# A change to a kernel

A Trainium2 kernel in raw Bass. Each change is traced through the code before it is run; then its result is given, and at the end why.

## The inputs

From the reference program:

~~~python
D_MODEL = 2048
BATCH = 1
SEQ = 256
DEPTH = 1
MEM_LEN = 256
EPS = 1e-6
SG_CHUNK = 128
SG_GROUPS = 8
SG_WIDTH = D_MODEL // 2
SG_GROUP_DIM = SG_WIDTH // SG_GROUPS
GLA_HEADS = 4
GLA_DK = D_MODEL // 2
GLA_DV = D_MODEL
GLA_HEAD_K = GLA_DK // GLA_HEADS
GLA_HEAD_V = GLA_DV // GLA_HEADS
GLA_GATE_RANK = 16
GLA_TAU = 16.0
GLA_CHUNK = 64
GLA_LOG_DECAY_MIN = -1.0
XA_HEADS = 4
XA_HEAD_DIM = 128
XA_WIDTH = XA_HEADS * XA_HEAD_DIM
D_FF = 5632
CONV_WIDTH = 3
IN_SPLITS = (2 * SG_WIDTH, GLA_DK, GLA_DK, GLA_DV, GLA_DV, GLA_GATE_RANK, D_MODEL, D_MODEL)
N_IN = 2 * SG_WIDTH + 2 * GLA_DK + 2 * GLA_DV + GLA_GATE_RANK + 2 * D_MODEL
CHUNK = 64
D_MIX = D_MODEL
ATTN_WIDTH = D_MIX // 2
SSD_WIDTH = D_MIX - ATTN_WIDTH
ATTN_HEAD_DIM = 128
ATTN_Q_HEADS = ATTN_WIDTH // ATTN_HEAD_DIM
ATTN_KV_HEADS = 2
ROPE_THETA = 500000.0
ROPE_PARTIAL_DIV = 4
IDX_HEADS = 16
IDX_HEAD_DIM = 64
IDX_TOPK_MAX = 256
Q_BLOCK = 128
SSD_HEAD_DIM = 64
SSD_HEADS = SSD_WIDTH // SSD_HEAD_DIM
def setup_inputs(seed=0):
    out = dict(first_inputs(seed))
    for name, value in second_inputs(seed + 1).items():
        if name != "x":
            out[name + "_2"] = value
    return out
def setup_inputs(seed=0):
    import zlib
    import numpy as np
    out = dict(_drawn_inputs(seed))
    spreads = {}
    factors = {'conv_b_2': 8.0, 'd_skip_2': 8.0, 'ssd_norm_w_2': 3.147, 'ln_b_2': 5.571, 'sg_ln_b': 2.875}
    for name, (base, spread) in spreads.items():
        noise = np.random.default_rng([zlib.crc32(name.encode()), seed]).standard_normal(out[name].shape)
        drawn = base * np.exp(spread * noise) if base else spread * noise
        out[name] = __import__('jax').numpy.asarray(drawn.astype(out[name].dtype))
    for name, factor in factors.items():
        out[name] = (out[name] * factor).astype(out[name].dtype)
    return out
~~~

## The kernel

This version passes the check below. Parts that the changes do not touch are left out, as marked.

~~~python
import numpy as np
import concourse.bass as bass
from concourse import mybir
F = mybir.dt.float32
R = mybir.dt.float32r
ALU = mybir.AluOpType
ACT = mybir.ActivationFunctionType
AX = mybir.AxisListType
SEQ = 256
D = 2048
KC = D // 128
FF = 5632
# ... lines 13 to 51 left out
class Group:
    def __init__(self, name, w, kcs, cols, kind, x, chunk=4, k_off=0, k_first=0, seven=()):
        self.name, self.w, self.kcs, self.cols, self.kind, self.x = name, w, kcs, cols, kind, x
        self.chunk, self.k_off, self.k_first, self.seven = chunk, k_off, k_first, seven
        self.width = sum(c for _, c in cols)
class Unit:
    def __init__(self, n, gi, ui, k, nk, g):
        self.n, self.gi, self.ui, self.k, self.nk, self.g = n, gi, ui, k, nk, g
        self.last = (ui + 1) * g.chunk >= g.kcs
# ... lines 61 to 65 left out
class Chain:
    def __init__(self, sem):
        self.sem, self.n = sem, 0
    def add(self, ins):
        ins.then_inc(self.sem, 1)
        self.n += 1
        return self.n
# ... lines 73 to 75 left out
def groups_of(I):
    w_in, w2, up, down = I["w_in"][0], I["w_in_2"][0], I["ffn_w_up"][0], I["ffn_w_down"][0]
    out = []
    def add(*a, **k):
        out.append(Group(*a, **k))
    for i in range(2):
        add("vs%d" % i, w_in, KC, [(1024 + 512 * i, 512)], "tok", "h1")
    for i in range(4):
        add("u%d" % i, w_in, KC, [(256 * i, 256)], "feat", "h1", chunk=8)
    for i in range(4):
        add("ma%d" % i, w_in, KC, [(8208 + 512 * i, 512)], "tok", "h1")
    for i in range(4):
        add("pa%d" % i, I["w_proj_a"][0], 8, [(512 * i, 512)], "tok", "ya")
    add("glr", w_in, KC, [(8192, 32), (8192, 32), (8192, 32), (8192, 16)], "thin", "h1", chunk=16)
    for i in range(4):
# ... lines 91 to 98 stand in the diff
        add("mb%d" % i, w_in, KC, [(10256 + 512 * i, 512)], "tok", "h1")
    for i in range(4):
        add("pb%d" % i, I["w_proj_b"][0], KC, [(512 * i, 512)], "tok", "yb")
    for i in range(4):
        add("wo%d" % i, I["w_out"][0], KC, [(512 * i, 512)], "tok", "mg")
    for i in range(2):
        add("xk%d" % i, I["xa_wk"][0], KC, [(256 * i, 256)], "feat", "mem", chunk=8)
    for i in range(2):
        add("xq%d" % i, I["xa_wq"][0], KC, [(256 * i, 256)], "feat", "h2", chunk=8)
    add("xv", I["xa_wv"][0], KC, [(0, 512)], "tok", "mem")
    for i in range(4):
        add("xo%d" % i, I["xa_wo"][0], 4, [(512 * i, 512)], "tok", "ox")
    for half in range(2):
        for i in range(HF // 2):
            c0 = half * HF * 128 + 256 * i
            if half == i == 0:
                add("uf0", up, KC, [(0, 256), (FF, 256)], "tok", "h3")
                continue
            add("ug%d_%d" % (half, i), up, KC, [(c0, 256)], "feat", "h3", chunk=8)
            add("uu%d_%d" % (half, i), up, KC, [(FF + c0, 256)], "feat", "h3", chunk=8)
        for i in range(2 - half):
            add("dw%d%d" % (half, i), down, HF, [(1024 * i, 1024)], "wide", "ac", chunk=2, k_off=half * HF, seven=SEVEN)
        for i in range(2, 4) if half else ():
            add("dn1%d" % i, down, HF, [(512 * i, 512)], "tok", "ac", k_off=half * HF)
    add("qi0", w2, KC, [(2560, 512)], "tok", "h4")
    add("kiw", w2, KC, [(3584, 80), (6704, 48)], "thin", "h4", chunk=16)
    add("qi1", w2, KC, [(3072, 512)], "tok", "h4")
    add("kv", w2, KC, [(1024, 512)], "tok", "h4")
    for i in range(8):
        add("xb%d" % i, w2, KC, [(4688 + 256 * i, 256)], "feat", "h4", chunk=8)
    for i in range(2):
        add("q2%d" % i, w2, KC, [(512 * i, 512)], "tok", "h4")
    for i in range(2):
        add("zs%d" % i, w2, KC, [(3664 + 512 * i, 512)], "tok", "h4")
    for i in range(4):
        add("za%d" % i, w2, KC, [(1536 + 256 * i, 256)], "feat", "h4", chunk=8, k_first=8 * (i == 3))
    for i in range(4):
        add("w2%d" % i, I["w_out_2"][0], KC, [(512 * i, 512)], "tok", "mix", k_first=8 * (i == 0))
    return out
def units_of(groups):
    units = []
    for gi, g in enumerate(groups):
        for ui, k in enumerate(list(range(g.k_first, g.kcs, g.chunk)) + list(range(0, g.k_first, g.chunk))):
            units.append(Unit(len(units), gi, ui, k, min(g.chunk, g.kcs - k), g))
    return units
BESIDE = {
# ... lines 145 to 148 left out
    ("ma0", 1): ["sg_mix0"], ("ma0", 2): ["sg_mix2"], ("ma1", 2): ["gate_zero"], ("ma2", 0): ["h1_forms0"], ("ma2", 2): ["h1_forms1"], ("ma3", 0): ["h1_forms2"], ("pa1", 0): ["gate_w"], ("q0", 0): ["gate_g"],
    ("q0", 0.5): ["gate2_0"], ("q0", 1): ["gate2_1"], ("q0", 1.5): ["gate2_2"], ("q1", 0): ["gate2_3", "gate_log"],
# ... lines 151 to 157 stand in the diff
    ("mb0", 3): ["gla_turn0"], ("mb1", 0): ["gla_turn4"], ("mb1", 1): ["gla_turn8"], ("mb1", 2): ["gla_turn12"],
    ("pb1", 2): ["mg_turn0"], ("pb2", 2): ["mg_turn1"], ("pb3", 2): ["mg_turn2"], ("wo0", 1): ["mg_turn3"],
# ... lines 160 to 166 left out
    ("dw00", 9): ["dw00_sums"], ("dw01", 9): ["dw01_sums"], ("dw10", 9): ["dw10_sums"],
# ... lines 168 to 188 left out
BANKS = {
    "x_spread": 1, "sg_mix0": 2, "sg_mix2": 2, "mg_turn0": 2, "mg_turn1": 2, "mg_turn2": 2, "mg_turn3": 2,
    "gate2_0": 1, "gate2_1": 1, "gate2_2": 1, "gate2_3": 1, "gla_scores0": 2, "gla_scores2": 2,
    "gla_out0": 2, "gla_out1": 2, "gla_out2": 2, "gla_out3": 2,
# ... lines 193 to 199 stand in the diff
    "ssd_spread0": 2, "ssd_spread1": 2, "ssd_spread2": 2, "ssd_spread3": 2,
    "ssd_y0": 1, "ssd_y1": 1, "ssd_y2": 1, "ssd_y3": 1, "at_scores0": 4, "at_scores1": 4, "at_turn0": 2, "at_turn1": 4,
# ... lines 202 to 212 left out
PAIRS = {"h1": (5, 1, 3), "ac": SEVEN}
UNIT_BY_UNIT = ("xk0", "xk1", "xq0", "xq1", "za3")
def build(nc, I, cst_d, out_d):
# ... lines 216 to 220 left out
    def tile(name, kb, shape, dt=F):
        t = nc.alloc_sbuf_tensor_at(name, shape, dt, offset=BASE + int(kb * KB))
        return t[:, :] if len(shape) == 2 else t[:, :, :]
# ... lines 224 to 226 left out
    RAW, SPL, XT, A, B, C, G, DD, M, K0 = 0, 24, 72, 104, 120, 128, 148, 164, 180, 196
# ... lines 228 to 231 left out
    uf_parts = tile("uf_h", A + 4, [128, 2048], R), tile("uf_l", B, [128, 2048], R)
    qf_parts = tile("qf_h", G, [128, 2048], R), tile("qf_l", G + 22, [128, 2048], R)
    end_parts = tile("end_h", A, [128, 2048], R), tile("end_l", A + 8, [128, 2048], R)
    xt = tile("xt", XT, [128, 2 * KC, 256], R)
# ... lines 236 to 243 left out
    VT = tile("vt", K0 + 4, [128, V_END])
# ... lines 245 to 259 left out
    xin = tile("xin", DD - 0.0625, [128, KC + KC * SEQ])
    x_ap = tile("x_tok", M, [128, 2, D])
    junk0 = tile("junk0", C, [128, D])
    sgb = tile("sgb", B + 4, [128, 1024])
    vs = tile("vs", A, [128, 2, 1024])
    uT = tile("uT", A + 8, [128, 8, 256])
# ... lines 266 to 268 left out
    yaT = tile("yaT", C, [128, 16, 256], R)
# ... lines 270 to 272 left out
    sig_a = tile("sig_a", M, [128, 2, D])
    qT = tile("qT", A, [128, 8, 256])
    kT = tile("kT", A + 8, [128, 8, 256])
    bT = tile("bT", B, [128, 8, 256])
    E = tile("E", C, [128, 8, 512])
    q23 = tile("q23", C + 16, [128, 8, 128])
# ... lines 279 to 281 left out
    vh = tile("vh", DD, [128, 2, D], R)
    vl = tile("vl", G, [128, 2, D], R)
    og = tile("og", G, [128, 2, D])
    AT = tile("AT", A + 8, [128, 4, 512])
    ATh = tile("AT_h", B, [128, 4, 512], R)
    ATl = tile("AT_l", A + 8, [128, 4, 512], R)
    o_t = tile("o", C, [128, 2, D])
    junk_o = tile("junk_o", C + 16, [128, 512])
    x_sum = tile("x_sum", DD + 4.5, [128, 512])
    x_form = [tile("x_form%d" % i, DD + 6.5 + 2 * i, [128, 512]) for i in range(len(PAIRS["h1"]))]
    h1_form_h = tile("h1_form_h", LOW, [128, 4 * len(PAIRS["h1"]), 128], R)
    h1_form_l = tile("h1_form_l", LOW + 6, [128, 4 * len(PAIRS["h1"]), 128], R)
    ybT = tile("ybT", A, [128, 2, (G - A) * 256], R)
# ... lines 295 to 301 stand in the diff
    mrb = tile("mrb", K0 + 8.75, [128, 256])
    memT = tile("memT", DD, [128, 2 * KC, 256], R)
    memTh, memTl = by_part(memT)
    junkB = tile("junkB", B, [128, D])
    junk_wo = tile("junk_wo", B + 4, [128, 512])
    junk_xo = tile("junk_xo", A, [128, 512])
    junk_dn = tile("junk_dn", C + 16, [128, 512])
    gb = tile("gb", G, [128, D])
    yA = tile("yA", A, [128, 2, D])
    kxT = tile("kxT", G + 8, [128, 4, 256])
    vx = tile("vx", G + 12, [128, 2, 512])
    qxT = tile("qxT", A, [128, 4, 256])
    px = tile("px", A + 4, [128, 8, 256])
    pxT = tile("pxT", B, [128, 8, 256])
    oxh = tile("oxh", A + 12, [128, 4, 256], R)
    oxl = tile("oxl", C + 16, [128, 4, 256], R)
    yM = tile("yM", M, [128, 2, D])
    yA2 = tile("yA2", A, [128, 2, D])
    uft = tile("uft", M, [128, 2, 512])
    ach = tile("ach", G, [128, HF, 256], R)
    acl = tile("acl", G + 22, [128, HF, 256], R)
    cvt = [tile("cv%d" % s, B + 4 * s, [128, 1024]) for s in range(2)]
    upt = [tile("up0", C + 16, [128, 1024]), tile("up1", M + 12, [128, 1024])]
# ... lines 325 to 331 stand in the diff
    for its in (dif, dif_l, dif_h):
        its["dw01"], its["og1"] = its["dw00"], its["og0"]
    part = [tile("part%d" % q, XT + 16 + 2 * q, [128, 512]) for q in range(2)]
    x2_d = nc.dram_tensor("x2_kept", [128, 2, D], F).ap()
    qi = tile("qi", A, [128, 2, 1024])
    qiT = tile("qiT", A + 8, [128, 8, 256])
    kv = tile("kv", B, [128, 2, 512])
    kaT = tile("kaT", B + 4, [128, 2, 256])
    score = tile("score", B + 6, [128, 2, 256])
    amask = tile("amask", C + 16, [128, 2, 256])
    rt = [tile("rt%d" % i, C + 18 + 0.5 * i, [128, 128]) for i in range(4)]
# ... lines 343 to 348 left out
    xb = tile("xb", M, [128, 16, 256])
# ... lines 350 to 352 left out
    cbm = tile("cbm", M, [128, 4, 384])
# ... lines 354 to 358 left out
    sel = tile("sel", M + 8, [48, 16, 128], R)
    ncs, suf = dl1, do1[:, 0:16]
    qa = tile("qa", A, [128, 2, 1024])
    qaT = tile("qaT", A + 8, [128, 8, 256])
    pa = tile("pa", M, [128, 8, 256])
    paT = tile("paT", M + 8, [128, 2, 1024])
    oaT = tile("oaT", A, [128, 8, 256])
# ... lines 366 to 369 left out
    y5 = tile("y5", M, [128, 2, D])
# ... lines 371 to 373 left out
    bst = tile("bst", B, [128, 2, 48])
    forms = {"h1": (h1_form_h, h1_form_l), "ac": (form_h, form_l)}
# ... lines 376 to 380 left out
    operand = {"h1": (xth, xtl), "ya": (yaTh, yaTl), "yb": (ybTh, ybTl), "mg": (xth, xtl), "mem": (memTh, memTl),
# ... lines 382 to 384 left out
    def cell(name, n=1):
        if name not in cells:
            cells[name] = st[:, used[0]:used[0] + n]
            used[0] += n
            assert used[0] <= 256
        return cells[name]
    ps = [[nc.alloc_psum_tensor("ps%d%d" % (s, b), [128, 512], F)[:, :] for b in range(2)] for s in range(2)]
    ms = [nc.alloc_psum_tensor("pm%d" % b, [128, 512], F)[:, :] for b in range(4)]
    def gcols(c0):
        return lambda k: VT[:, c0 + k:c0 + k + 1]
    def sem(name):
        return nc.alloc_semaphore("s_" + name)
    s_raw0 = [sem("raw0_%d" % j) for j in range(8)]
    s_raw = [sem("raw%d" % i) for i in range(3)]
    s_hi, s_lo, s_high, s_used = sem("hi"), sem("lo"), sem("high"), sem("used")
    s_hi_own, s_lo_own = sem("hi_own"), sem("lo_own")
    s_acc, s_accfree = sem("acc"), [sem("accfree%d" % i) for i in range(2)]
    s_full, s_free = [sem("full%d" % b) for b in range(4)], [sem("free%d" % b) for b in range(4)]
    s_even = sem("even")
    s_dve, s_act, s_v2a, s_a2v = sem("dve"), sem("act"), sem("v2a"), sem("a2v")
    s_vec, s_cst, s_rows = sem("vec"), sem("cst"), sem("rows")
    s_x, s_xt = [sem("xin%d" % j) for j in range(5)], [sem("xtok%d" % j) for j in range(4)]
    s_sgw, s_sgln, s_wg2, s_wgz = sem("sgw"), sem("sgln"), sem("wg2"), sem("wgz")
    s_mem, s_memf, s_x2nd = [sem("mem%d" % tb) for tb in range(2)], [sem("memf%d" % j) for j in range(4)], sem("x2nd")
# ... lines 409 to 415 stand in the diff
    s_x2, s_x2r, s_ac = sem("x2"), sem("x2r"), sem("ac")
    s_x3h = sem("x3h")
    s_form = sem("form")
    s_dif, s_difh, s_difl, s_diffree = sem("dif"), sem("difh"), sem("difl"), sem("diffree")
    s_x2out, s_x2in = sem("x2out"), sem("x2in")
    s_ki2, s_qir, s_kvr, s_qar = sem("ki2"), sem("qir"), sem("kvr"), sem("qar")
    s_adt, s_xdt, s_W, s_pa, s_yn, s_mixa = sem("adt"), sem("xdt"), sem("W"), sem("pa"), sem("yn"), sem("mixa")
    s_silu, s_sel = sem("silu"), sem("sel")
    s_half, s_diag = sem("half"), sem("diag")
    s_yo = sem("yo")
# ... lines 426 to 437 left out
    def banks_of(g):
        if g.kind == "wide":
# ... lines 440 to 463 left out
    def evacuated(name, b=1):
        b = 0 if by_name[name].kind == "thin" else b
        return s_accfree[banks_of(by_name[name])[b][0]], read_count[name, b]
# ... lines 467 to 469 left out
    seven = [u.n for u in units if u.ui in u.g.seven]
# ... lines 471 to 512 left out
        elif x in ("h3", "h4"):
# ... lines 514 to 554 left out
    def low_free(n):
        sem, count = parts_free(n)
        return s_used if sem is s_high else sem, count
# ... lines 558 to 572 left out
    def tensor_program(p):
# ... lines 574 to 621 left out
        def gla_scores(h0):
            p.wait_ge(s_ks, 3)
            p.wait_ge(s_qs, 3)
            for h, u in zip((h0, h0 + 1), use["gla_scores%d" % h0]):
                b = room(u)
                for i, (e0, q) in enumerate(((EO[1], qT[:, :, 0:128]), (EO[2], q23), (EO[3], qT[:, :, 128:256]))):
                    for d in range(2):
                        t = mm(b[:, 128 * i:128 * i + 128], E[:, 2 * h + d, e0:e0 + 128], q[:, 2 * h + d, :], d == 0, d == 1)
# ... lines 630 to 636 stand in the diff
                for sb in range(cb + 1):
                    k = slice(128 * (cb + sb), 128 * (cb + sb) + 128)
                    mm(b, ATh[:, h, k], vh[:, sb, c], sb == 0, False)
                    mm(b, ATl[:, h, k], vh[:, sb, c], False, False)
                    t = mm(b, ATh[:, h, k], vl[:, sb, c], False, sb == cb)
# ... lines 642 to 655 left out
        def xa_scores():
            p.wait_ge(*evacuated("xq1"))
# ... lines 658 to 672 left out
        def xa_out():
            for u in use["xa_turn"]:
                p.wait_ge(u.free_sem, u.free)
            for mc in range(2):
                p.wait_ge(*evacuated("xv", mc))
# ... lines 678 to 697 left out
        def uf0_turn():
            for up, u in enumerate(use["uf0_turn"]):
                b = room(u)
                for j in range(2):
                    for tb in range(2):
                        p.wait_ge(*evacuated("uf0", tb))
# ... lines 704 to 714 left out
        def part_kiw():
            u, = use["part_kiw"]
            b = room(u)
            p.wait_ge(*evacuated("kiw"))
# ... lines 719 to 940 left out
        def wide(u):
# ... lines 942 to 965 left out
        def seven_products(u):
# ... lines 967 to 978 left out
            if u.g.x == "h1":
                p.wait_ge(s_form, PAIRS["h1"].index(u.ui) + 1)
# ... lines 981 to 1084 left out
    def scalar_program(a):
        own, to_v, from_v = Chain(s_act), Chain(s_a2v), Chain(s_v2a)
        last = {}
        def act(out, in_, func, bias=0.0, scale=1.0):
            return a.activation(out, in_, func, bias=bias, scale=scale)
        def heard():
            a.wait_ge(s_v2a, from_v.tick())
# ... lines 1092 to 1105 left out
        def split_hi(n):
# ... lines 1107 to 1110 left out
            act(parts(n)[0][:, 0:u.m], raw[s][:, 0:u.m], ACT.Copy).then_inc(hi_ready(n)[0], 1)
        def dif_hi(n):
# ... lines 1113 to 1115 left out
            for q in range(2):
                a.wait_ge(s_dif, 2 * m + q + 1)
                act(dif_h[g][q], dif[g][q], ACT.Copy).then_inc(s_difh, 1)
        def dw_sums(name):
            u = use[name + "_sums"][0]
            full(u)
            if name[:2] in gate:
                c = 1024 * int(name[2])
                act(gate[name[:2]][:, 0, c:c + 512], u.ap, ACT.Copy).then_inc(u.free_sem, 1)
            elif name == "dw10":
                act(part[0], u.ap, ACT.Copy).then_inc(u.free_sem, 1)
            else:
                i = int(name[3])
                a.wait_ge(s_used, after("xo3"))
                act(yA2[:, 0, 1024 * i:1024 * i + 512], u.ap, ACT.Copy).then_inc(u.free_sem, 1)
# ... lines 1131 to 1139 left out
        def hi_piece(n, j):
            c = slice(512 * j, 512 * j + 512)
            a.wait_ge(s_raw0[4 * n + j], 16)
            act(wh[n][:, c], raw[n][:, c], ACT.Copy).then_inc(s_hi, 1)
        def h1(k0):
# ... lines 1145 to 1154 left out
        def evac_vs(i, blocks):
            for tb in blocks:
                filled("vs%d" % i, tb)
                a.wait_ge(s_xr, tb + 1)
                act(vs[:, tb, i * 512:(i + 1) * 512], ps[set_of["vs%d" % i]][tb], ACT.Gelu,
                    scale=cell("x0n%d" % tb)).then_inc(s_accfree[set_of["vs%d" % i]], 1)
        def evac_u(i):
            heard()
            o = uT[:, 2 * i:2 * i + 2, :]
            to_v.add(act(o, o, ACT.Gelu))
        def sg_mix(i0):
            for i in (i0, i0 + 1):
                heard()
                to_v.add(act(yaTh[:, 2 * i:2 * i + 2, :], v3(yaf[i % 2], 256), ACT.Copy))
        def gate_w():
            a.wait_ge(s_wg2, 64)
            to_v.add(act(wg2P, wg2, ACT.Copy))
        def gate_g():
            a.wait_ge(*evacuated("glr"))
            to_v.add(act(glrP, glrT, ACT.Copy))
        def gate_log():
# ... lines 1176 to 1180 left out
            t = own.add(act(tmpG, tmpG, ACT.Exp, scale=-1.0))
            a.wait_ge(s_act, t)
            to_v.add(act(tmpG, tmpG, ACT.Ln, bias=1.0))
        def gate_exp():
            heard()
            last["eb"] = to_v.add(act(flat(bT), tmpG, ACT.Exp))
        def gate_exp_spans(d):
            t = act(E[:, d:d + 4, :], E[:, d:d + 4, :], ACT.Exp)
            if d == 4:
                to_v.add(t)
        def gla_scores(h0):
            a.wait_ge(s_qs, 1)
            for h, u in zip((h0, h0 + 1), use["gla_scores%d" % h0]):
                a.wait_ge(u.free_sem, u.free)
                to_v.add(act(ATh[:, h, 0:384], AT[:, h, 0:384], ACT.Copy))
        def evac_v(i, blocks):
            name = "v%d" % i
            a.wait_ge(s_ya, 4)
            for tb in blocks:
                filled(name, tb)
                to_v.add(act(vh[:, tb, 512 * i:512 * i + 512], ps[set_of[name]][tb], ACT.Copy, scale=cell("x0n%d" % tb)))
        def gla_out(h):
            for cb, u in enumerate(use["gla_out%d" % h]):
# ... lines 1204 to 1209 stand in the diff
                c = 1024 * int(name[2]) + 512 * (b % 2)
                o = gate[name[:2]][:, b // 2, c:c + 512]
                to_v.add(act(o, o, ACT.Silu if name[:2] == "og" else ACT.Sigmoid, scale=cell("x0n%d" % (b // 2))))
        def h1_forms(i):
            heard()
            to_v.add(act(h1_form_h[:, 4 * i:4 * i + 4, :], v3(x_form[i], 128), ACT.Copy))
# ... lines 1216 to 1220 left out
        def evac_m(name, to, blocks):
            c = slice(512 * int(name[2]), 512 * int(name[2]) + 512)
            for tb in blocks:
                filled(name, tb)
                act(to[:, tb, c], ps[set_of[name]][tb], ACT.Sigmoid, scale=cell("x0n%d" % tb)).then_inc(
                    s_accfree[set_of[name]], 1)
        def mg_turn(i):
            a.wait_ge(s_used, after("mb3"))
            for j, u in enumerate(use["mg_turn%d" % i]):
                k = 4 * i + 2 * j
                full(u)
                to_v.add(act(xth[:, k:k + 2, :], v3(u.ap, 256), ACT.Copy))
# ... lines 1233 to 1241 left out
        def mem_split(k0):
# ... lines 1243 to 1245 left out
            for k in range(k0, k0 + 4):
                to_v.add(act(memTh[:, k, :], mem_in[:, k, :], ACT.Copy, scale=VT[:, 44 + k:45 + k]))
# ... lines 1248 to 1325 left out
        def evac_up(half, i, up):
# ... lines 1327 to 1331 left out
            for b in range(2):
# ... lines 1333 to 1338 left out
                to_v.add(act(cv[s][q], upt[s][:, 256 * q:256 * q + 256], ACT.Identity, bias=VT[:, 128 + k:129 + k],
                             scale=VT[:, 512 + k:513 + k]))
# ... lines 1341 to 1357 left out
        def evac_dn1(i, blocks):
            for tb in blocks:
                j = tb * 4 + i
                a.wait_ge(*evacuated("dn1%d" % i, tb))
                square("junk_dn", junk_dn, yA2[:, tb, i * 512:(i + 1) * 512], cell("part3", 8)[:, j:j + 1])
        def evac_dw10():
            for tb in range(2):
                for n in range(2):
                    a.wait_ge(*evacuated("dw10", 2 * tb + n))
# ... lines 1367 to 1406 left out
        def evac_xb(i):
            a.wait_ge(s_used, after("dn13"))
            for b in range(2):
                c = 2 * i + b
                a.wait_ge(*evacuated("xb%d" % i, b))
                t = act(xb[:, c, :], xbt[i % 2][:, 256 * b:256 * b + 256], ACT.Identity, bias=VT[:, 84 + c:85 + c],
                        scale=VT[:, 640 + 48 + c:640 + 49 + c])
# ... lines 1414 to 1423 left out
        def ssd_rows():
            full(use["ssd_cb2"][1])
            a.wait_ge(s_adt, 1)
            act(sel, bc(sel1.unsqueeze(2), [48, 16, 128]), ACT.Copy).then_inc(s_sel, 1)
# ... lines 1428 to 1433 left out
        def at_scores(qb):
            nk = 128 * (qb + 1)
            for h2 in range(0, 8, 2):
                heard()
                for h in (h2, h2 + 1):
                    t = a.activation(pa[:, h, 0:nk], pa[:, h, 0:nk], ACT.Exp, bias=cell("anm", 8)[:, h:h + 1], scale=XS,
                                     accum_out=cell("asm", 8)[:, h:h + 1])
                to_v.add(t)
# ... lines 1442 to 1457 left out
        def evac_za(i):
            a.wait_ge(*evacuated("za%d" % i))
            to_v.add(act(zz[i], zz[i], ACT.Silu))
        def mix_attn(tiles):
            for i in tiles:
# ... lines 1463 to 1465 left out
                to_v.add(act(xth[:, c, :], v3(zz[i], 256), ACT.Copy))
# ... lines 1467 to 1473 left out
        beside = {
            "h1_12": lambda: h1(12), "x_squares0": lambda: x_squares(0),
            "x_squares1": lambda: x_squares(1), "x_norm": x_norm, "vs0_out": lambda: evac_vs(0, (0, 1)), "sg_norm0": lambda: root("sg0"), "sg_norm1": lambda: root("sg1"),
            "sg_mix0": lambda: sg_mix(0), "sg_mix2": lambda: sg_mix(2), "mg_turn0": lambda: mg_turn(0), "mg_turn1": lambda: mg_turn(1),
            "mg_turn2": lambda: mg_turn(2), "mg_turn3": lambda: mg_turn(3), "gate_w": gate_w, "gate_log": gate_log, "gate_exp": gate_exp,
            "gate_exp_spans0": lambda: gate_exp_spans(0), "gate_exp_spans4": lambda: gate_exp_spans(4),
# ... lines 1480 to 1485 stand in the diff
            "mem_split4": lambda: mem_split(4), "mem_split8": lambda: mem_split(8), "mem_split12": lambda: mem_split(12),
            "norm1a": norm1a, "norm1b": norm1b, "h2_a": lambda: h2("a", 0), "h2_b": lambda: h2("b", 8),
# ... lines 1488 to 1491 left out
            "dw00_sums": lambda: dw_sums("dw00"), "dw01_sums": lambda: dw_sums("dw01"), "dw10_sums": lambda: dw_sums("dw10"),
# ... lines 1493 to 1503 left out
        def evac(name, blocks):
            kind, i = name[:-1], int(name[-1]) if name[-1].isdigit() else 0
            if name == "vs1":
# ... lines 1507 to 1512 stand in the diff
                evac_m(name, sig_a if kind == "ma" else sig_b, blocks)
            elif name == "glr":
# ... lines 1515 to 1527 left out
            elif name == "dw10":
# ... lines 1529 to 1581 left out
    def vector_program(v):
# ... lines 1583 to 1590 left out
        def stt(out, a, s, b, op0, op1):
            return v.scalar_tensor_tensor(out=out, in0=a, scalar=s, in1=b, op0=op0, op1=op1)
# ... lines 1593 to 1601 left out
        def heard(t=None):
            v.wait_ge(s_a2v, t or from_act.tick())
# ... lines 1604 to 1632 left out
        def dif_lo(n):
# ... lines 1634 to 1639 left out
            tt(d[0], bc(r[:, 1:2, :], [128, 2, 512]), r[:, 0:4:3, :], ALU.subtract).then_inc(s_dif, 1)
# ... lines 1641 to 1643 left out
            tt(d[1][:, 1, :], r[:, 2, :], d[1][:, 0, :], ALU.subtract).then_inc(s_dif, 1)
# ... lines 1645 to 1648 left out
        def split_turned(uses, gcol, k0, dst_h, dst_l):
            for i, u in enumerate(uses):
                full(u)
                heard()
                for j, s in ((0, s_even), (1, u.free_sem)):
                    k = k0 + 2 * i + j
                    stt(dst_l[:, k, :], u.ap[:, 256 * j:256 * j + 256], gcol(k), dst_h[:, k, :].bitcast(F), ALU.mult,
                        ALU.subtract).then_inc(s, 1)
# ... lines 1657 to 1661 left out
        def x_lo(k):
            heard()
            stt(xtl[:, k, :], xin[:, KC + 256 * k:KC + 256 * k + 256], xin[:, k:k + 1], xth[:, k, :].bitcast(F), ALU.mult,
                ALU.subtract).then_inc(s_h1, 1)
# ... lines 1666 to 1669 left out
        def h1(k0):
# ... lines 1671 to 1693 left out
        def normal(name, o, r=rb):
            v.wait_ge(*evacuated(name))
            return tt(o, o, bc(r.unsqueeze(1), [128, 2, 256]), ALU.mult)
        def sg_norm(tb):
            v.wait_ge(*evacuated("vs0"))
            v.wait_ge(*evacuated("vs1"))
# ... lines 1700 to 1713 left out
        def sg_mix(i0):
            heard(last["u"])
            v.wait_ge(s_rows, 64)
            for i, u in zip((i0, i0 + 1), use["sg_mix%d" % i0]):
                full(u)
                if i >= 2:
                    v.wait_ge(s_ya, i - 1)
# ... lines 1721 to 1727 left out
                lo_part(yaTl[:, 2 * i:2 * i + 2, :], v3(yaf[i % 2], 256), yaTh[:, 2 * i:2 * i + 2, :]).then_inc(s_ya, 1)
# ... lines 1729 to 1737 left out
        def evac_pa(i, blocks):
            name = "pa%d" % i
            for tb in blocks:
                v.wait_ge(*evacuated("ma%d" % i, tb))
# ... lines 1742 to 1805 left out
        def gate_q():
            heard(last["eb"])
            step(last["q"])
            t = own.add(stt(flat(qT), flat(qT), 1.0 / 16.0, flat(bT), ALU.mult, ALU.mult))
# ... lines 1810 to 1826 left out
        def gla_scores(h0):
# ... lines 1828 to 1834 left out
            for h in (h0, h0 + 1):
                heard()
                lo_part(ATl[:, h, 0:384], AT[:, h, 0:384], ATh[:, h, 0:384]).then_inc(s_at, 1)
        def evac_v(i, blocks):
            name = "v%d" % i
            for tb in blocks:
                filled(name, tb)
                heard()
                c = slice(512 * i, 512 * i + 512)
# ... lines 1844 to 1849 stand in the diff
                last["ossq"] = from_act.tick()
        def gla_rstd():
            heard(last["ossq"])
            rstd("or", cell("ossq", 8), 512, EPS, 8)
        def evac_gate(name, tb):
            step(last[name])
            filled(name, tb)
            for n in range(2):
# ... lines 1858 to 1864 stand in the diff
            a11, a21, a12, a22 = [x_sum[:, 128 * q:128 * q + 128] for q in range(4)]
            s1, s2, s3, s4 = [x_form[i][:, 128 * q:128 * q + 128] for q in range(4)]
            v.wait_ge(s_h1, KC)
            step(own.add(tt(v3(x_sum, 256), xth[:, k:k + 2, :].bitcast(F), xtl[:, k:k + 2, :].bitcast(F), ALU.add)))
            tt(s1, a21, a22, ALU.add)
            step(own.add(tt(s3, a21, a11, ALU.subtract)))
            step(own.add(tt(s2, s3, a22, ALU.add)))
            to_act.add(tt(s4, a12, s2, ALU.subtract))
            heard()
            lo_part(h1_form_l[:, 4 * i:4 * i + 4, :], v3(x_form[i], 128), h1_form_h[:, 4 * i:4 * i + 4, :]).then_inc(s_form, 1)
        def gla_gate(h):
            step(last["or"])
            heard(last["gate_og%d" % (h // 2)])
            for cb in range(2):
                j, o = cb * 4 + h, o_t[:, cb, 512 * h:512 * h + 512]
                stt(o, o, cell("or", 8)[:, j:j + 1], og[:, cb, 512 * h:512 * h + 512], ALU.mult, ALU.mult).then_inc(s_yb, 1)
# ... lines 1881 to 1883 left out
        def evac_pb(i, blocks):
            name, c = "pb%d" % i, slice(512 * i, 512 * i + 512)
            for tb in blocks:
                v.wait_ge(*evacuated("mb%d" % i, tb))
# ... lines 1888 to 1890 left out
                v.wait_ge(*evacuated(name, tb))
                v.wait_ge(*evacuated("pa%d" % i, tb))
# ... lines 1893 to 1914 left out
        def mem_split(k0):
            free(use["mg_turn3"][1])
            for k in range(k0, k0 + 4):
                heard()
                stt(memTl[:, k, :], mem_in[:, k, :], VT[:, 44 + k:45 + k], memTh[:, k, :].bitcast(F), ALU.mult,
                    ALU.subtract).then_inc(s_memx, 1)
# ... lines 1921 to 1929 left out
        def norm1a():
            v.wait_ge(*evacuated("wo2"))
            v.wait_ge(*evacuated("wo3"))
# ... lines 1933 to 2006 left out
        def add_x2(tb, quarters):
            step(last["p2%d" % tb])
            for i in range(4):
                v.wait_ge(*evacuated("xo%d" % i, tb))
            for q in quarters:
                c = slice(512 * q, 512 * q + 512)
                stt(xx[:, tb, c], yM[:, tb, c], cell("p2%d" % tb), xx[:, tb, c], ALU.mult, ALU.add).then_inc(s_x2, 1)
        def h3_lo(tb, i, t=None):
# ... lines 2015 to 2069 left out
        def evac_up(half, i, up):
# ... lines 2071 to 2078 left out
            if up and i == HF // 2 - 1:
                both(o[1], name, 1)
                v.wait_ge(*evacuated(name, 0))
                to_act.add(tt(o[0], o[0], rb, ALU.mult))
            else:
                v.wait_ge(*evacuated(name, 0))
                to_act.add(tt(o[0], o[0], rb, ALU.mult))
                both(o[1], name, 1)
            v.wait_ge(*evacuated(name, 1))
            to_act.add(tt(o[1], o[1], rb, ALU.mult))
            conv_up(half, i, up)
        def conv_up(half, i, up):
# ... lines 2091 to 2104 left out
            gate, up_ = cvt[s][:, 0:512], cvt[s][:, 512:1024]
# ... lines 2106 to 2126 left out
        def dw_sums(name):
            e1, e5, e7, e6 = use[name + "_sums"]
            full(e5)
            full(e7)
            full(e6)
            free(e1)
            if name == "dw10":
                one, two = part
                y = [yA2[:, tb, 512 * n:512 * n + 512] for tb in range(2) for n in range(2)]
                for b in range(4):
                    v.wait_ge(*evacuated("dw00", b))
                step(own.add(tt(y[0], y[0], one, ALU.add)))
                tt(one, e6.ap, one, ALU.add).then_inc(e6.free_sem, 1)
                free(e6)
                tt(two, e7.ap, one, ALU.add).then_inc(e7.free_sem, 1)
                free(e7)
                own.add(tt(one, e5.ap, one, ALU.add))
                step(own.add(tt(y[2], y[2], two, ALU.add)))
                tt(two, e5.ap, two, ALU.add).then_inc(e5.free_sem, 1)
                own.add(tt(y[1], y[1], one, ALU.add))
                free(e5)
                last[name] = own.add(tt(y[3], y[3], two, ALU.add))
                return
            to, i = {"dw": yA2, **gate}[name[:2]], int(name[-1])
            y = [to[:, tb, 1024 * i + 512 * n:1024 * i + 512 * n + 512] for tb in range(2) for n in range(2)]
            if name[:2] == "dw":
                free(use["h3_1"][3])
            tt(y[3], e6.ap, y[0], ALU.add).then_inc(e6.free_sem, 1)
            free(e6)
            tt(y[2], e7.ap, y[3], ALU.add).then_inc(e7.free_sem, 1)
            last[name] = own.add(tt(y[1], e5.ap, y[3], ALU.add))
            step(last[name])
            free(e7)
            tt(y[3], e5.ap, y[2], ALU.add).then_inc(e5.free_sem, 1)
            free(e5)
        def evac_dw(name, tb):
# ... lines 2163 to 2165 left out
            for n in range(2):
                o = yA2[:, tb, 1024 * i + 512 * n:1024 * i + 512 * n + 512]
                tt(o, bank(name, 2 * tb + n), o, ALU.add).then_inc(evacuated(name, 2 * tb + n)[0], 1)
            if name == "dw10" and tb:
                v.wait_ge(s_gb3, 16)
                for b in range(4):
                    c = slice(512 * (b % 2), 512 * (b % 2) + 512)
                    v.wait_ge(*evacuated(name, b))
                    heard()
                    last["y3"] = own.add(tt(yA2[:, b // 2, c], yA2[:, b // 2, c], gb3[:, c], ALU.mult))
        def evac_dn1(i, blocks):
            name = "dn1%d" % i
            c = slice(512 * i, 512 * i + 512)
            for tb in blocks:
                o = yA2[:, tb, c]
                v.wait_ge(*evacuated("dw01", 2 * tb + i - 2))
# ... lines 2182 to 2186 left out
        def y3_last(tb):
# ... lines 2188 to 2190 left out
            v.wait_ge(*evacuated("dn13", tb))
# ... lines 2192 to 2202 left out
        def x3(tb, quarters):
            for q in quarters:
                c = slice(512 * q, 512 * q + 512)
                y = yA2[:, tb, c] if q < 3 else yM[:, tb, 0:512]
                stt(xx[:, tb, c], y, cell("r3%d" % tb), xx[:, tb, c], ALU.mult, ALU.add).then_inc(s_x3h, 1)
        def h4_lo(tb, i, t=None):
# ... lines 2209 to 2213 left out
        def x3_out():
            v.wait_ge(s_x2in, 32)
            for b in range(4):
                v.wait_ge(*evacuated("dw01", b))
# ... lines 2218 to 2307 left out
        def evac_qi(i, blocks):
            name = "qi%d" % i
            free(use["h4_1"][3])
            for tb in blocks:
# ... lines 2312 to 2314 left out
                v.wait_ge(*evacuated(name, tb))
# ... lines 2316 to 2366 left out
        def evac_kv(blocks):
            v.wait_ge(s_x3h, 8)
            for tb in blocks:
                filled("kv", tb)
                v.tensor_copy(kv[:, tb, :], ps[set_of["kv"]][tb]).then_inc(s_accfree[set_of["kv"]], 1)
                v.wait_ge(*evacuated("kv", tb))
# ... lines 2373 to 2450 left out
        def evac_q2(i, blocks):
            name = "q2%d" % i
            for tb in blocks:
# ... lines 2454 to 2456 left out
                v.wait_ge(*evacuated(name, tb))
# ... lines 2458 to 2492 left out
        def ssd_gate(i):
            v.wait_ge(*evacuated("zs%d" % i))
# ... lines 2495 to 2545 left out
        def evac_w2(i, blocks):
# ... lines 2547 to 2549 left out
            for tb in blocks:
# ... lines 2551 to 2554 left out
                stt(y5[:, tb, c], xx[:, tb, c], ALPHA, ps[set_of[name]][tb], ALU.mult, ALU.add).then_inc(
                    s_accfree[set_of[name]], 1)
                v.wait_ge(*evacuated(name, tb))
# ... lines 2558 to 2579 left out
        def layer_norm(tb, scaled):
# ... lines 2581 to 2584 left out
            t = own.add(stt(nb, cell("lnmv%d" % tb, 2)[:, 0:1], -1.0, r, ALU.mult, ALU.mult))
# ... lines 2586 to 2591 left out
            t = own.add(stt(lnt[:, c], lg[:, c], nb, lb[:, c], ALU.mult, ALU.add))
            step(t)
            step(scaled)
            for q in QUARTERS[tb]:
# ... lines 2596 to 2601 left out
                stt(y5[:, tb, c], y5[:, tb, c], r, term, ALU.mult, ALU.add).then_inc(s_yo, 1)
        beside = {
            "h1_12": lambda: h1(12), "x_squares0": lambda: x_squares(0),
# ... lines 2605 to 2608 left out
            "gate_scan": gate_scan, "gate_spans012": lambda: gate_spans((0, 1, 2)),
            "gate_spans3": lambda: gate_spans((3,)), "gate_exp": gate_exp, "gate_exp_spans4": gate_exp_spans4,
            "gate_q": gate_q, "gate_k12": lambda: gate_k((1, 2)), "gate_k3": lambda: gate_k((3,)),
# ... lines 2612 to 2617 stand in the diff
            "gla_turn4": lambda: gla_turn(4), "gla_turn8": lambda: gla_turn(8), "gla_turn12": lambda: gla_turn(12),
            "mem_sums": mem_sums, "mem_scale": mem_scale, "mem_spread": mem_spread, "mem_split0": lambda: mem_split(0),
            "mem_split4": lambda: mem_split(4), "mem_split8": lambda: mem_split(8), "mem_split12": lambda: mem_split(12),
# ... lines 2621 to 2625 left out
            "dw00_sums": lambda: dw_sums("dw00"), "dw01_sums": lambda: dw_sums("dw01"), "dw10_sums": lambda: dw_sums("dw10"),
# ... lines 2627 to 2647 left out
        def evac_wide(name, tb):
            if name[:2] in gate:
# ... lines 2650 to 2652 left out
        def evac(name, blocks):
            kind, i = name[:-1], int(name[-1]) if name[-1].isdigit() else 0
            if by_name[name].kind == "wide":
# ... lines 2656 to 2767 left out
        for tb in range(2):
# ... lines 2769 to 2773 left out
    def pool_program(e):
# ... lines 2775 to 2792 left out
        for tb in range(2):
# ... lines 2794 to 2801 left out
        for tb in range(2):
            e.dma_start(xx[:, tb, :], x_src[:, tb, :]).then_inc(s_x2nd, 16)
        e.wait_ge(*evacuated("wo3"))
# ... lines 2805 to 2807 left out
        for tb in range(2):
# ... lines 2809 to 2811 left out
        e.wait_ge(*evacuated("dw10", 3))
        e.wait_ge(s_x2out, 32)
        for tb in range(2):
# ... lines 2815 to 2857 left out
    laid.update((name, a) for name, a in inputs.items() if name not in packed)
# ... lines 2859 to 2869 left out
~~~

## The check

Each version is built for the chip and then run in the instruction-level simulator with its race detector on. The run must end, and the outputs must be finite and agree with the reference within bounds. A version can fail by a data race, a semaphore race, a deadlock, NaN or inf, wrong values, a read of memory that it has not written, or a refusal by the build. The simulator fills memory that was never written with NaN and refuses most reads of bytes that still belong to an earlier tile. The race detector takes semaphore waits and drains, with what follows from them, as order. Queue order serves between TensorE's matmuls and transposes, except in the row-tile case below; on another engine it does not order a compute instruction's write after an earlier compute instruction's read, whatever the distance. It also counts as data races, when nothing orders them, two engines on one PSUM bank and 32-partition quadrant, reads included; two matmuls from different row tiles of one tiling mode into one bank and quadrant; and two Pool instructions in which different Q7 cores both read or both write the same 16 partitions, the cores being counted from each operand's start partition. A wait on an engine's compute instruction covers its earlier compute instructions. Most reads of SBUF or PSUM bytes last written under another tensor's name are refused, padding included.

## Change 1, to the kernel above

~~~diff
--- before.py
+++ after.py
@@ -91,8 +91,9 @@
         add("q%d" % i, w_in, KC, [(2048 + 256 * i, 256)], "feat", "h1", chunk=8)
     for i in range(4):
         add("k%d" % i, w_in, KC, [(3072 + 256 * i, 256)], "feat", "h1", chunk=8)
-    for i in range(4):
+    for i in range(2):
         add("v%d" % i, w_in, KC, [(4096 + 512 * i, 512)], "tok", "h1")
+    add("vw0", w_in, KC, [(5120, 1024)], "wide", "h1", chunk=2, seven=(3, 5))
     for i in range(2):
         add("og%d" % i, w_in, KC, [(6144 + 1024 * i, 1024)], "wide", "h1", chunk=2, seven=(1, 3, 5)[1 - i:])
     for i in range(4):
@@ -151,7 +152,7 @@
     ("q2", 0): ["gate_la"], ("q2", 1): ["gate_scan"], ("q3", 0): ["gate_spans012"], ("q3", 1): ["gate_spans3", "gate_exp"],
     ("k0", 0): ["gate_exp_spans0"], ("k0", 1): ["gate_q"], ("k1", 0): ["gate_exp_spans4"],
     ("v0", 1): ["gate_k12"], ("v0", 3): ["gate_k3"],
-    ("v1", 2): ["gla_scores0"], ("v2", 0): ["gla_scores2"],
+    ("v1", 2): ["gla_scores0"], ("vw0", 0): ["gla_scores2"], ("vw0", 6): ["vw0_sums"],
     ("og0", 0): ["gla_out0", "gla_out1"], ("og0", 1): ["gla_out2", "gla_out3"], ("og0", 6): ["og0_sums"],
     ("og0", 4.5): ["gla_rstd"], ("og1", 2): ["gla_gate0"], ("og1", 4): ["gla_gate1"], ("og1", 6): ["og1_sums"],
     ("mb0", 0): ["gla_gate2"], ("mb0", 1): ["gla_gate3"],
@@ -193,7 +194,7 @@
     "gla_turn0": 2, "gla_turn4": 2, "gla_turn8": 2, "gla_turn12": 2,
     "mem_spread": 1,
     "h2_a": 4, "h2_b": 4, "xa_scores": 4, "xa_turn": 4, "xa_out": 4, "h3_0": 4, "h3_1a": 2, "h3_1b": 2, "x2_spread": 1, "uf0_turn": 2, "h4_0": 4, "h4_1a": 2, "h4_1b": 2,
-    "og0_sums": 4, "og1_sums": 4, "dw00_sums": 4, "dw01_sums": 4, "dw10_sums": 4,
+    "vw0_sums": 4, "og0_sums": 4, "og1_sums": 4, "dw00_sums": 4, "dw01_sums": 4, "dw10_sums": 4,
     "part_kiw": 1, "turn_qi0": 2, "turn_ki": 1, "turn_qi1": 2, "turn_k": 1,
     "index00": 2, "index01": 2, "index02": 2, "index03": 2, "index10": 2, "index11": 2, "index12": 2, "index13": 2,
     "turn_xs0": 2, "turn_xs1": 2, "ssd_sums": 2, "ssd_cb0": 2, "ssd_cb2": 2, "turn_q0": 2, "turn_q1": 2,
@@ -295,7 +296,8 @@
     ybTh, ybTl = v3(ybT[:, 0, 0:KC * 256], 256), v3(ybT[:, 1, 0:KC * 256], 256)
     EO, E0 = [0, 64, 192, 384], [0, 0, 0, 128]
     sig_b = tile("sig_b", DD, [128, 2, D])
-    gate = {"og": og}
+    v_sum = tile("v_sum", C + 8, [128, 2, 1024])
+    gate = {"vw": v_sum, "og": og}
     xx = tile("xx", C, [128, 2, D])
     mem_in = tile("mem_in", C, [128, KC, 256])
     junk_m = tile("junk_m", C + 16, [128, 1024])
@@ -325,7 +327,7 @@
     gb3 = tile("gb3", B, [128, D])
     form_h = tile("form_h", C, [128, 4 * len(SEVEN), 128], R)
     form_l = tile("form_l", C + 8, [128, 4 * len(SEVEN), 128], R)
-    at_dif = {"og0": ((A, A + 4), (A + 8, A + 12)), "dw00": ((B, B + 4), (C + 16, M + 12)), "dw10": ((XT, XT + 4), (XT + 8, XT + 12))}
+    at_dif = {"vw0": ((A, A + 4), (C, C + 4)), "og0": ((A, A + 4), (A + 8, A + 12)), "dw00": ((B, B + 4), (C + 16, M + 12)), "dw10": ((XT, XT + 4), (XT + 8, XT + 12))}
     dif, dif_l = [{g: [tile("%s_%s%d" % (name, g, q), kb, [128, 1024], dt) for q, kb in enumerate(at[0])]
                    for g, at in at_dif.items()} for name, dt in (("dif", F), ("dif_l", R))]
     dif_h = {g: [tile("dif_h_%s%d" % (g, q), kb, [128, 1024], R) for q, kb in enumerate(at[1])] for g, at in at_dif.items()}
@@ -409,7 +411,7 @@
     s_gb1, s_gb2, s_gb3, s_ln, s_out = sem("gb1"), sem("gb2"), sem("gb3"), sem("ln"), sem("out")
     s_ones, s_xr, s_swt = sem("ones"), sem("xr"), sem("swt")
     s_wgp, s_glp = sem("wgp"), sem("glp")
-    s_at = sem("at")
+    s_at, s_vw = sem("at"), sem("vw")
     s_h1, s_vsn, s_ya, s_qs, s_ks, s_yb = sem("h1"), sem("vsn"), sem("ya"), sem("qs"), sem("ks"), sem("yb")
     s_mt, s_memr, s_memx, s_x1h, s_px = sem("mt"), sem("memr"), sem("memx"), sem("x1h"), sem("px")
     s_kx = sem("kx")
@@ -630,7 +632,10 @@
                 t.then_inc(u.full_sem, 1)
         def gla_out(h):
             p.wait_ge(s_at, h + 1)
-            p.wait_ge(*evacuated("v%d" % h))
+            if h < 2:
+                p.wait_ge(*evacuated("v%d" % h))
+            else:
+                p.wait_ge(s_vw, 4)
             c = slice(512 * h, 512 * h + 512)
             for cb, u in enumerate(use["gla_out%d" % h]):
                 b = room(u)
@@ -1204,6 +1209,12 @@
                 a.wait_ge(u.free_sem, u.free)
                 j = cb * 4 + h
                 square("junk_o", junk_o, o_t[:, cb, 512 * h:512 * h + 512], cell("ossq", 8)[:, j:j + 1])
+        def evac_vw(name):
+            a.wait_ge(s_ya, 4)
+            for b in range(4):
+                a.wait_ge(*evacuated(name, b))
+                c = 512 * (b % 2)
+                to_v.add(act(vh[:, b // 2, 1024 + c:1536 + c], v_sum[:, b // 2, c:c + 512], ACT.Copy, scale=cell("x0n%d" % (b // 2))))
         def evac_gate(name):
             for b in range(4):
                 a.wait_ge(*evacuated(name, b))
@@ -1480,6 +1491,7 @@
             "gla_scores0": lambda: gla_scores(0), "gla_scores2": lambda: gla_scores(2), "gla_out0": lambda: gla_out(0), "gla_out1": lambda: gla_out(1), "gla_out2": lambda: gla_out(2),
             "gla_out3": lambda: gla_out(3), "gla_rstd": lambda: root("or", 8), "gla_turn0": lambda: gla_turn(0),
             "gla_turn4": lambda: gla_turn(4), "gla_turn8": lambda: gla_turn(8), "gla_turn12": lambda: gla_turn(12),
+            "vw0_sums": lambda: dw_sums("vw0"),
             "og0_sums": lambda: dw_sums("og0"), "og1_sums": lambda: dw_sums("og1"), "h1_forms0": lambda: h1_forms(0),
             "h1_forms1": lambda: h1_forms(1), "h1_forms2": lambda: h1_forms(2),
             "mem_sums": mem_sums, "mem_scale": mem_scale, "mem_split0": lambda: mem_split(0),
@@ -1507,6 +1519,8 @@
                 evac_vs(i, blocks)
             elif kind == "u":
                 evac_u(i)
+            elif kind == "vw":
+                evac_vw(name)
             elif kind in gate:
                 evac_gate(name)
             elif kind in ("ma", "mb"):
@@ -1844,6 +1858,7 @@
                 stt(vl[:, tb, c], ps[set_of[name]][tb], cell("x0n%d" % tb), vh[:, tb, c].bitcast(F), ALU.mult,
                     ALU.subtract).then_inc(s_accfree[set_of[name]], 1)
         def gla_out(h):
+            v.wait_ge(s_vw, 4)
             for cb, u in enumerate(use["gla_out%d" % h]):
                 full(u)
                 v.tensor_copy(o_t[:, cb, 512 * h:512 * h + 512], u.ap).then_inc(u.free_sem, 1)
@@ -1858,7 +1873,14 @@
                 c = 1024 * int(name[2]) + 512 * n
                 o = gate[name[:2]][:, tb, c:c + 512]
                 tt(o, bank(name, 2 * tb + n), o, ALU.add).then_inc(evacuated(name, 2 * tb + n)[0], 1)
-            if tb:
+            if name == "vw0":
+                if tb:
+                    for b in range(4):
+                        heard()
+                        c = 512 * (b % 2)
+                        stt(vl[:, b // 2, 1024 + c:1536 + c], v_sum[:, b // 2, c:c + 512], cell("x0n%d" % (b // 2)),
+                            vh[:, b // 2, 1024 + c:1536 + c].bitcast(F), ALU.mult, ALU.subtract).then_inc(s_vw, 1)
+            elif tb:
                 last["gate_" + name] = [from_act.tick() for _ in range(4)][3]
         def h1_forms(i):
             k = 2 * PAIRS["h1"][i]
@@ -2612,6 +2634,7 @@
             "gla_scores0": lambda: gla_scores(0), "gla_scores2": lambda: gla_scores(2), "gla_out0": lambda: gla_out(0),
             "gla_out1": lambda: gla_out(1), "gla_out2": lambda: gla_out(2), "gla_out3": lambda: gla_out(3),
             "gla_rstd": gla_rstd, "gla_gate0": lambda: gla_gate(0), "gla_gate1": lambda: gla_gate(1),
+            "vw0_sums": lambda: dw_sums("vw0"),
             "og0_sums": lambda: dw_sums("og0"), "og1_sums": lambda: dw_sums("og1"), "h1_forms0": lambda: h1_forms(0),
             "h1_forms1": lambda: h1_forms(1), "h1_forms2": lambda: h1_forms(2),
             "gla_gate2": lambda: gla_gate(2), "gla_gate3": lambda: gla_gate(3), "gla_turn0": lambda: gla_turn(0),
~~~

### Trace

1. The hunks in order.
- `groups_of`: v2 and v3 go; "vw0" comes, w_in columns 5120..6143, "wide", chunk 2, seven (3, 5).
- `BESIDE`: gla_scores2 moves to ("vw0", 0); vw0_sums is at 6.
- `BANKS`: vw0_sums takes 4.
- Tile `v_sum` at C + 8, [128, 2, 1024]; `gate` gains "vw".
- `at_dif`: vw0 takes A, A+4 for dif and dif_l, and C, C+4 for dif_h.
- Semaphore `s_vw`.
- Tensor `gla_out`: heads 2, 3 wait s_vw >= 4.
- Scalar `evac_vw`, its dispatch, and the sums entry.
- Vector `gla_out` waits s_vw >= 4; `evac_gate` gets a vw0 branch; sums entry.

2. Columns. V spans 4096..6143. v0 and v1 cover 4096..5119, and vw0 covers 5120..6143. KC = 16 and chunk 2 give units ui 0..7, so 3, 5 and the sums at 6 exist. The `vh` target for b = 0 is `vh[:, 0, 1024:1536]`, b = 1 is `[:, 0, 1536:2048]`, b = 3 is `[:, 1, 1536:2048]`. Tensor head 2 reads columns 1024..1535 and head 3 reads 1536..2047. They match, and the token scale `x0n` uses b // 2, the same token block.

3. Bytes. `v_sum` is 2*1024*4 = 8 KiB: C+8..C+16. dif_h holds C..C+8. `E` is C..C+16, `q23` C+16..C+20, `qT` A..A+8, `AT`/`ATl` A+8..A+16, `ATh` B..B+8. So vw0 dif lies on qT, dif_h on E of heads 0 and 1, and v_sum on E of heads 2 and 3. ATh and ATl, which gla_out still needs, are untouched. That explains why dif_h is not at A+8 as it is for og0.

4. Are the score reads of qT and E over before the dif writes of unit 3? The last are those of gla_scores2 at ("vw0", 0). Scalar's part waits `a.wait_ge(u.free_sem, u.free)` for both banks, and its input AT comes from Vector reading the filled banks. Both engines are thus behind the matmuls once past that point. The place of the unit 3 difference in each program is in lines left out. The version above gives a yardstick: og0 seven is (3, 5), its dif_h lies at A+8 over ATl, and ATl is read by gla_out3 at ("og0", 1), two units before. Here the gap is three units. A lookahead that clears the first clears this one, though a wait specific to og0 could be hidden. Nothing printed shows a race.

5. Unit 5 difference buffers, and og0's at the same A, A+4. The reuse count s_diffree is in left-out lines. Between vw0 unit 5 and og0 unit 3, Vector also passes `filled("vw0", tb)`, a wait on all vw0 products. The og0 dif writes come after that if evacuation precedes og0's later units, which step 8 supports. Closed as far as printed.

6. Operand forms. `p.wait_ge(s_form, PAIRS["h1"].index(u.ui) + 1)` asks 3 for ui 3 and 1 for ui 5. The three forms are made at ma2 and ma3, before q, k and v, and og0 and og1 already read them later from LOW. Moving the first reader earlier within that life is sound. x_form at DD+6.5 lies under vh, but the forms end before v0.

7. Sum banks. Before: gla_scores 4, gla_out 8, og0_sums 4. Now 4 more come between. gla_scores2 takes two at unit 0, and no beside entry takes a bank between units 3 and 6, so accumulation is undisturbed. Four extra leave any four-bank rotation unchanged. `dw_sums`: name[2] = "0" gives c = 0, so scalar writes `v_sum[:, 0, 0:512]`. Vector does `free(e1)`, then y[3], y[2], y[1], y[3]; each slice is inside 1024 columns. `y[3]`'s second write is closed by `free(e5)`, y[1] by `step(last[name])` in evac_gate. All four slices are written under the name v_sum before they are read.

8. Can `v.wait_ge(s_vw, 4)` in gla_out0 at ("og0", 0) wait on increments that come later on Vector's own queue? It needs evac_gate("vw0", 1) traced first. The passing code has the same need: gla_gate2 at ("mb0", 0) does `heard(last["gate_og1"])`, and this key is set only in evac_gate("og1", 1). The lookup would fail at build if a wide group's evacuation followed the next group's unit 0 entries. So Vector emits all four increments before gla_out0.

9. Scalar side of the same cycle. Scalar's gla_out0 waits on Vector's copies, which wait on s_vw, which needs evac_vw's four activations. If scalar ran gla_out0 before evac_vw, that would hang. The scalar loop is left out. The chain counts must agree: Vector takes four ticks in evac_gate, then the ossq ticks. Vector's order is evacuation then gla_out, and v3 to og0 used the same order on both engines. No printed line puts wide groups elsewhere on scalar; this stays a small risk. evac_vw itself waits `evacuated(name, b)`, filled by Vector's adds for tb 0 and 1, all emitted before its first `heard()`. Those adds depend on no activation of `evac_vw`. No cycle.

10. Visibility within Vector. The tt writes v_sum and the stt later reads it. The Trainium skill's Vector page says queue order alone does not make such a read safe. Here the tt increments accfree, scalar waits on it, and Vector's `heard()` waits on scalar, so the chain covers it. The stt reads vh after the same `heard()`. Four ticks on each side: a2v stays aligned.

11. o_t over v_sum and dif_h. o_t is C..C+16, the riskiest overwrite. Block cb = 1 covers v_sum. Its last readers are scalar's four activations, all heard before the fourth stt, and the four stt reads, whose completions make s_vw 4. The copy waits s_vw >= 4, so both are closed. Block cb = 0 covers dif_h; its matmul readers end before the filled wait that precedes the evacuation.

12. vl at G against og at G. og is first written by og0_sums at ("og0", 6), after gla_out3 at 1 as before. Tensor heads 2 and 3 wait s_vw >= 4, which follows vh through `heard()` and vl directly. Only Vector raises s_vw, exactly 4 times, and all waits ask for 4, so no two increments can satisfy a wait differently.

13. Legality. Scalar writes a float32r tile from SBUF, and stt takes SBUF operands with a [128, 1] scalar, as evac_v does with PSUM. Each has a legal engine and memory. Accumulator banks: two "tok" groups give way to one wide group. og0 to og1 is already wide after wide.

14. Weighing. No certain fault is found. The riskiest access is the o_t copy over v_sum, closed by `v.wait_ge(s_vw, 4)`. The remaining exposure is the hidden scalar order of step 9 and hidden difference waits of step 4. The forecast is that it passes.

Verdict before the run: it passes the check (chance of passing: 77 in 100).

### Result

The version passed the check. It also gave the right result on a Trainium2 chip.

## Why change 1 passed

A near version failed with a data race:

~~~text
RaceCondition: Single-core race (core 0)
WRITE(o_113) without proper synchronization with prior op READ(v_sum_123) which is DVE instruction #278, but this WRITE is only synchronized with DVE instructions through #277.
[cut]
~~~

From that version to this one:

~~~diff
--- before.py
+++ after.py
@@ -1859,4 +1859,5 @@
                     ALU.subtract).then_inc(s_accfree[set_of[name]], 1)
         def gla_out(h):
+            v.wait_ge(s_vw, 4)
             for cb, u in enumerate(use["gla_out%d" % h]):
                 full(u)
~~~

The weakest place is the reuse of C + 8..C + 16. `v_sum` lies there, and so does block cb = 1 of `o_t`. For head h, `o_t[:, 1, 512h:512h+512]` covers exactly the quarter of `v_sum` that the `stt` for b = h reads in `evac_gate`.

Heads 2 and 3 are ordered through TensorE: their matmuls wait `p.wait_ge(s_vw, 4)` and Vector's `full(u)` waits on those matmuls. Heads 0 and 1 wait for v0 or v1 and `s_at`, not for `s_vw`, so `full(u)` says nothing about the four `stt` reads. `v.wait_ge(s_vw, 4)` at the top of Vector's `gla_out` supplies that order, since each `stt` ends in `.then_inc(s_vw, 1)`.

The near version lacks only this line. Its message names a write of `o` after a DVE read of `v_sum`, instruction #278, with order only through #277. Likely #278 is the b = 0 `stt` and #277 the last add, which Scalar's `evacuated(name, b)` wait and Vector's `heard()` cover; the message does not name them. The deciding rule is the check's: on an engine other than TensorE, queue order does not order a compute instruction's write after an earlier compute instruction's read.

The trace in hindsight. The forecast was right. Step 11 decided it: it names the copy into `o_t` over `v_sum` and the wait on `s_vw`. It does not say that heads 2 and 3 were already covered through TensorE and only heads 0 and 1 needed the line. Steps 4, 5, 9 and 13 rested partly on left-out lines: the placement and reuse waits of the difference buffers, Scalar's order of evacuation and `gla_out`, and the accumulator bank assignment. The pass settles those doubts for the simulator's check: no race in the difference buffers and no cycle. The chip run adds a right result. It does not show what the missing wait would do there.

To carry over. When a staging buffer is placed under a later output tile, match each output slice to the staging bytes it covers and find a wait on the last readers for every slice. A wait on another engine that guards only the later heads leaves the earlier ones open, even when reader and writer share the Vector queue.
